# A change to a kernel

A Trainium2 kernel in Tile. Each change is traced through the code before it is run; then its result is given, and at the end why.

## The inputs

From the reference program:

~~~python
D_MODEL = 1024
BATCH = 1
SEQ = 1024
DEPTH = 1
CHUNK = 64
PLE_DIM = 256
HG_HEADS = 4
HG_DK = 128
HG_DV = 128
HG_WIDTH = HG_HEADS * HG_DV
SB_HEADS = 8
SB_DH = 64
SB_WIDTH = SB_HEADS * SB_DH
Q_BLOCK = 128
D_FF = 2816
CONV_W = 3
DN_ALPHA = (2 * DEPTH) ** 0.25
DN_BETA = (8 * DEPTH) ** -0.25
LN_EPS = 1e-5
RMS_EPS = 1e-6
F_FLOOR = 1e-30
SPLITS = (HG_HEADS * HG_DK, HG_HEADS * HG_DK, HG_WIDTH, HG_WIDTH,
          SB_WIDTH, SB_WIDTH, SB_WIDTH, D_MODEL, D_MODEL)
IN_COLS = int(sum(SPLITS))
SPLIT_IDX = tuple(int(v) for v in np.cumsum(SPLITS)[:-1])
kernel_name = "hgrn2_stickbreaking_gated_hybrid_deepnorm"
_drawn_inputs = setup_inputs
def setup_inputs(seed: int = 0) -> dict:
    key = jax.random.key(seed)
    ks = jax.random.split(key, 20)
    f32 = jnp.float32
    nrm = lambda k, shape, s: jax.random.normal(k, shape, f32) * s
    return {
        "x": nrm(ks[0], (BATCH, SEQ, D_MODEL), 1.0),
        "p": nrm(ks[1], (DEPTH, BATCH, SEQ, PLE_DIM), 1.0),
        "lb_logits": 1.0 + nrm(ks[2], (DEPTH, HG_HEADS * HG_DK), 0.1),
        "w_in": nrm(ks[3], (DEPTH, D_MODEL, IN_COLS), D_MODEL ** -0.5),
        "hg_norm_g": 1.0 + nrm(ks[4], (DEPTH, HG_WIDTH), 0.02),
        "w_a": nrm(ks[5], (DEPTH, HG_WIDTH, D_MODEL), HG_WIDTH ** -0.5),
        "w_b": nrm(ks[6], (DEPTH, SB_WIDTH, D_MODEL), SB_WIDTH ** -0.5),
        "w_out": nrm(ks[7], (DEPTH, D_MODEL, D_MODEL), DN_BETA * D_MODEL ** -0.5),
        "ln1_g": 1.0 + nrm(ks[8], (DEPTH, D_MODEL), 0.02),
        "ln1_b": nrm(ks[9], (DEPTH, D_MODEL), 0.02),
        "w_up": nrm(ks[10], (DEPTH, D_MODEL, 2 * D_FF), D_MODEL ** -0.5),
        "conv_w": nrm(ks[11], (DEPTH, CONV_W, 2 * D_FF), CONV_W ** -0.5),
        "conv_b": nrm(ks[12], (DEPTH, 2 * D_FF), 0.02),
        "w_down": nrm(ks[13], (DEPTH, D_FF, D_MODEL), DN_BETA * D_FF ** -0.5),
        "w_pe": nrm(ks[14], (DEPTH, PLE_DIM, D_MODEL), PLE_DIM ** -0.5),
        "w_pg": nrm(ks[15], (DEPTH, D_MODEL, D_MODEL), D_MODEL ** -0.5),
        "ln2_g": 1.0 + nrm(ks[16], (DEPTH, D_MODEL), 0.02),
        "ln2_b": nrm(ks[17], (DEPTH, D_MODEL), 0.02),
    }
def setup_inputs(seed=0):
    import zlib
    import numpy as np
    out = dict(_drawn_inputs(seed))
    spreads = {}
    factors = {'hg_norm_g': 23.948,
     'ln1_g': 3.068,
     'ln1_b': 2.923,
     'conv_b': 6.906,
     'ln2_g': 8.163,
     'ln2_b': 8.211}
    for name, (base, spread) in spreads.items():
        noise = np.random.default_rng([zlib.crc32(name.encode()), seed]).standard_normal(out[name].shape)
        drawn = base * np.exp(spread * noise) if base else spread * noise
        out[name] = __import__('jax').numpy.asarray(drawn.astype(out[name].dtype))
    for name, factor in factors.items():
        out[name] = (out[name] * factor).astype(out[name].dtype)
    return out
~~~

## The kernel

This version passes the check below. Parts that the changes do not touch are left out, as marked.

~~~python
from contextlib import ExitStack
import concourse.bass as bass
import concourse.tile as tile
from concourse import mybir
from concourse._compat import with_exitstack
F32 = mybir.dt.float32
F32R = mybir.dt.float32r
U8 = mybir.dt.uint8
AF = mybir.ActivationFunctionType
ALU = mybir.AluOpType
PSUM = bass.MemoryType.PSUM
P = 128
D = 1024
T = 1024
KB = D // P
NFF = 22
ALPHA = 2.0 ** 0.25
# ... lines 18 to 40 stand in the diff
    psC = ctx.enter_context(tc.tile_pool(name="psC", bufs=1, space=PSUM))
    psA = tc.alloc_tile_pool(name="psA", bufs=3, space=PSUM)
# ... lines 43 to 53 stand in the diff
        return psB.tile([P, 512], F32, tag="b", name=name)
    def Z(name):
        nz[0] += 1
        if nz[0] % 4 == 0:
            return psD.tile([P, 512], F32, tag="d", name=name)
        return B(name)
    def C(name):
        return psC.tile([P, 512], F32, tag="c", name=name)
    mm = nc.tensor.matmul
    def split(hi, lo, src):
# ... lines 64 to 81 stand in the diff
        else:
            order = [(h, k) for h in halves for k in range(nkb)]
        for h, k in order:
            c = slice(h * 512, h * 512 + 512)
            o = ps[:, c] if ps.shape[-1] == T else ps
            mm3(o, wh(k), wl(k), mh(k)[:, c], ml(k)[:, c], k == 0, k == nkb - 1)
    def unit_fm(u):
        hi, lo = u
        h3 = hi.rearrange("p (k c) -> p k c", c=P)
        l3 = lo.rearrange("p (k c) -> p k c", c=P)
        return (lambda k: h3[:, k, :]), (lambda k: l3[:, k, :])
# ... lines 93 to 101 stand in the diff
        nc.sync.dma_start(out=raw[:, cs], in_=src[:, cs])
        split(hi[:, cs], lo[:, cs], raw[:, cs])
    def load_x(k, cuts):
        xr = G(f"xr{k}")
        xh.append(X(f"xh{k}"))
        xl.append(X(f"xl{k}"))
        for c0, c1 in zip(cuts, cuts[1:]):
            nc.sync.dma_start(out=xr[:, c0:c1], in_=xT[k][:, c0:c1])
            split(xh[k][:, c0:c1], xl[k][:, c0:c1], xr[:, c0:c1])
    load_qk(0, slice(0, 256))
    load_x(0, (0, 512, 1024))
    load_qk(1, slice(0, 256))
    load_x(1, (0, 1024))
    load_qk(0, slice(256, 1024))
    load_x(2, (0, 1024))
    load_qk(1, slice(256, 1024))
    for k in range(3, KB):
# ... lines 119 to 122 left out
    sraw = H("sraw")
    nc.sync.dma_start(out=sraw[:, :P], in_=sbm)
    nc.scalar.copy(out=idm[:, 0, :], in_=ident)
    nc.scalar.copy(out=idm[:, 1, :], in_=sraw[:, :P])
    mhg = cst.tile([P, NM], U8, name="mhg")
    mraw = G("mraw")
# ... lines 129 to 136 left out
    cv = cst.tile([P, 2 * NFF, 4], F32, name="cv")
    nc.sync.dma_start(out=cv, in_=conv)
# ... lines 139 to 151 left out
    nc.vector.tensor_tensor(out=lex, in0=lbl, in1=lmax, op=ALU.subtract)
# ... lines 153 to 156 left out
    nc.vector.tensor_tensor(out=lsm, in0=lex, in1=lsum, op=ALU.mult)
    lb = cst.tile([P, 4], F32, name="lb")
    nc.vector.tensor_tensor(out=lb, in0=lsm, in1=lsm, op=ALU.subtract)
    omlb = cst.tile([P, 4], F32, name="omlb")
    nc.vector.tensor_scalar(out=omlb, in0=lb, scalar1=-1.0, scalar2=1.0, op0=ALU.mult, op1=ALU.add)
    XH, XL = (lambda k: xh[k]), (lambda k: xl[k])
    jobs = []
    state = {"job": 0, "chunk": 0, "credit": 0.0}
    CH = 0.65
    def add_fm(c, name, evac):
        job = {"name": name}
        def load():
            job["u"] = load_w(w_in[c], name)
        def part(i, h, ks):
            if h not in job:
                job[h] = A(f"pi_{name}{h}")
# ... lines 173 to 179 stand in the diff
        def out(h):
            evac(job[h], h, slice(h * 512, h * 512 + 512))
        job["evac"] = {7: lambda: out(0), 15: lambda: out(1)}
        jobs.append(job)
    def add_qk0(units, evacs):
        job = {"name": "k0", "load": lambda: None}
        def part(k):
            for i in range(2):
                wh, wl = unit_fm(units[i])
                for h in range(2):
                    if k == 0:
                        job[i, h] = Z(f"pi_qk{i}{h}")
                    cs = slice(h * 512, h * 512 + 512)
                    mm3(job[i, h], wh(k), wl(k), xh[k][:, cs], xl[k][:, cs], k == 0, k == KB - 1)
        def out():
            for i in range(2):
                for h in range(2):
                    evacs[i](job[i, h], h, slice(h * 512, h * 512 + 512))
        job["parts"] = [lambda k=k: part(k) for k in range(KB)]
        job["evac"] = {KB - 1: out}
        jobs.append(job)
    def add_tm(c, name, evac):
        job = {"name": name}
        def load():
            us = [load_w(w_in[c + i], f"{name}{i}") for i in range(2)]
            job["h"] = [u[0].rearrange("p (k c) -> p k c", c=256) for u in us]
            job["l"] = [u[1].rearrange("p (k c) -> p k c", c=256) for u in us]
        def part(tb, kq):
# ... lines 208 to 210 left out
            ts = slice(tb * P, tb * P + P)
            for k in (2 * kq, 2 * kq + 1):
                kh = k // 4
                wh, wl = job["h"][kh][:, k % 4, :], job["l"][kh][:, k % 4, :]
                mm(o, lhsT=xh[k][:, ts], rhs=wh, start=k == 0, stop=False)
                mm(o, lhsT=xl[k][:, ts], rhs=wh, start=False, stop=False)
                mm(o, lhsT=xh[k][:, ts], rhs=wl, start=False, stop=k == KB - 1)
        job["load"] = load
        job["parts"] = [(lambda tb=tb, kq=kq: part(tb, kq)) for tb in range(8) for kq in range(4)]
        job["evac"] = {8 * i + 7: (lambda i=i: evac(i, job["ps"])) for i in range(4)}
        jobs.append(job)
    def load_job(i):
        if i < len(jobs) and not jobs[i].get("loaded"):
            jobs[i]["loaded"] = True
            jobs[i]["load"]()
# ... lines 226 to 229 left out
        job, c = jobs[i], state["chunk"]
# ... lines 231 to 250 left out
        job = next(j for j in jobs if j["name"] == name)
# ... lines 252 to 268 left out
    def q_out(p):
        def evac(psq, h, c):
            if h == 0:
                qk[p] = (G(f"qsa{p}", F32R), G(f"qsb{p}", F32R))
            qa, qb = qk[p]
            nc.scalar.copy(out=qa[0:64, c], in_=psq[0:64])
            nc.vector.tensor_tensor(out=qa[64:128, c], in0=psq[0:64], in1=qa[0:64, c].bitcast(F32), op=ALU.subtract)
            nc.scalar.copy(out=qb[64:128, c], in_=psq[64:128])
            nc.vector.tensor_tensor(out=qb[0:64, c], in0=psq[64:128], in1=qb[64:128, c].bitcast(F32), op=ALU.subtract)
        return evac
    def k_out(p):
        def evac(psk, h, c):
            if h == 0:
                qk[p] = qk[p] + tuple(G(f"{nm}{p}", F32R) for nm in ("kca", "kcb", "kla", "klb"))
            ka, kb, la, lb_ = qk[p][2:]
            for hi, lo, r, ro in ((ka, la, slice(0, 64), slice(64, 128)), (kb, lb_, slice(64, 128), slice(0, 64))):
                nc.scalar.copy(out=hi[r, c], in_=psk[r])
                nc.vector.tensor_copy(out=hi[ro, c], in_=hi[r, c].bitcast(F32))
                for o in (r, ro):
                    nc.vector.tensor_tensor(out=lo[o, c], in0=psk[r], in1=hi[r, c].bitcast(F32), op=ALU.subtract)
# ... lines 289 to 293 left out
    def add_vb(half):
        def evac(tp, ps):
            pv = ps.rearrange("p (t h d) -> p t h d", t=2, h=4)
            for i in range(2):
                if tp == 0:
                    v2[2 * half + i] = []
                if tp % 2 == 0:
                    t = G(f"v2_{2 * half + i}{tp}", F32R)
                    v2[2 * half + i].append(t.rearrange("p (t h c) -> p t h c", t=4, h=2))
                dst = v2[2 * half + i][-1][:, 2 * (tp % 2):2 * (tp % 2) + 2]
                src = pv[:, :, 2 * i:2 * i + 2, :]
                nc.scalar.copy(out=dst[:, :, :, 0:64], in_=src)
                nc.vector.tensor_tensor(out=dst[:, :, :, 64:128], in0=src,
                                        in1=dst[:, :, :, 0:64].bitcast(F32), op=ALU.subtract)
# ... lines 308 to 312 left out
    def sb_weights(p, hd, tb, ws):
        r, ro, nm = sb_names(p, hd)
# ... lines 315 to 318 left out
        W = (tb + 1) * P
        ts = slice(tb * P, tb * P + P)
        f = G(f"f{nm}{tb}")
        be = G(f"be{nm}{tb}")
        for s0 in range(0, W, 512):
            s1 = min(s0 + 512, W)
# ... lines 325 to 338 left out
    def sb_apply(p, hd, i, ws):
        r, ro, nm = sb_names(p, hd)
        av = C(f"av{nm}{i}")
        def transposed(b):
# ... lines 343 to 350 left out
            wh, wl = H(f"wth{nm}{i}{b}", F32R), H(f"wtl{nm}{i}{b}", F32R)
# ... lines 352 to 373 left out
        nc.scalar.copy(out=tmp[r, :256], in_=av[ro, :256])
        nc.vector.tensor_tensor(out=ob[p][r, i * 256:i * 256 + 256], in0=av[r, :256], in1=tmp[r, :256], op=ALU.add)
    def stick_breaking():
        slots = [(p, hd, i) for p in range(4) for hd in range(2) for i in range(4)]
        prev = None
        for n, (p, hd, i) in enumerate(slots):
# ... lines 380 to 399 left out
            prev = (p, hd, i, ws)
        for _ in sb_apply(*prev):
# ... lines 402 to 404 left out
    def add_ia(half):
        def evac(tp, ps):
            if tp == 0:
                va[half] = []
            if tp % 2 == 0:
                va[half].append(G(f"va{half}{tp}").rearrange("p (a b) -> p a b", b=256))
            dst = va[half][-1][:, 2 * (tp % 2):2 * (tp % 2) + 2]
            nc.scalar.copy(out=dst[:, 0], in_=ps[:, 0:256])
            nc.vector.stream_shuffle(dst[:, 1], ps[:, 256:512], [31 - i for i in range(32)])
        add_tm(8 + 2 * half, f"ia{half}", evac)
    def add_ga(half):
        def evac(tp, ps):
            if tp == 0:
                sga[half] = []
            if tp % 2 == 0:
                sga[half].append(G(f"sga{half}{tp}").rearrange("p (a b) -> p a b", b=256))
            dst = sga[half][-1][:, 2 * (tp % 2):2 * (tp % 2) + 2].rearrange("p a b -> p (a b)")
            nc.scalar.activation(dst, ps, AF.Sigmoid)
            nc.vector.tensor_tensor(out=dst, in0=ps, in1=dst, op=ALU.mult)
# ... lines 424 to 447 left out
    def key_rows(kt, tot, m):
        k5 = kt.rearrange("p (c e t) -> p c e t", c=4, e=2)
        t5 = tot.rearrange("p (c e g) -> p c e g", c=4, e=2)
        up = lambda e: (k5[:, :, e].rearrange("p c (g two m) -> p c g two m", two=2, m=m)[:, :, :, 0],
# ... lines 452 to 461 left out
    def hg_gen(h):
# ... lines 463 to 469 left out
        a2 = acc.rearrange("p (c t) -> p c t", c=4)
# ... lines 471 to 553 left out
        for hf in range(2):
# ... lines 555 to 560 left out
        for hf in range(2):
# ... lines 562 to 580 left out
        for hf in range(2):
# ... lines 582 to 605 left out
        for hf in range(2):
# ... lines 607 to 635 left out
    def add_gb(j):
        def evac(ps, h, c):
            if h == 0:
                mg[j] = G(f"m{j}")
            nc.scalar.activation(mg[j][:, c], ps, AF.Sigmoid)
# ... lines 641 to 654 left out
    def gate_a(j):
        def evac(ps, h, c):
            if h == 0:
                sga_[j] = [H(f"sg{j}{i}") for i in range(2)]
            nc.scalar.activation(sga_[j][h], ps, AF.Sigmoid)
# ... lines 660 to 677 left out
    def ln_gen(get, c0, n, emit, name):
        cs = slice(c0, c0 + n)
# ... lines 680 to 686 left out
        pm = C(f"{name}pm")
        mm(pm[:, :n], lhsT=ones, rhs=sa[:, :n], start=True, stop=True)
        ms = H(f"{name}ms")
        nc.scalar.copy(out=ms[:, :n], in_=pm[:, :n])
        first = {}
        for j in range(8):
            if j % 4 == 3:
                nc.gpsimd.tensor_tensor(out=get(j)[:, cs], in0=get(j)[:, cs], in1=ms[:, :n], op=ALU.subtract)
            else:
                nc.vector.tensor_tensor(out=get(j)[:, cs], in0=get(j)[:, cs], in1=pm[:, :n], op=ALU.subtract)
            if j < 2:
                nc.scalar.activation((sa, sb)[j][:, :n], get(j)[:, cs], AF.Square)
            else:
                q = H(f"{name}q{j}")
                nc.scalar.activation(q[:, :n], get(j)[:, cs], AF.Square)
                s = sb if j % 2 else sa
                eng = nc.gpsimd if j % 2 else nc.vector
                eng.tensor_tensor(out=s[:, :n], in0=s[:, :n], in1=q[:, :n], op=ALU.add)
        nc.vector.tensor_tensor(out=sa[:, :n], in0=sa[:, :n], in1=sb[:, :n], op=ALU.add)
        yield
        pv = C(f"{name}pv")
        for b in range(nb):
            mm(pv[:, b:b + 1], lhsT=sa[:, b * P:b * P + P], rhs=one1, start=True, stop=True)
        ss = sm.tile([P, 8], F32, tag="ss", name=f"{name}ss")
        nc.vector.tensor_scalar(out=ss[:, 0:nb], in0=pv[:, 0:nb], scalar1=1.0 / D, scalar2=LN_EPS, op0=ALU.mult, op1=ALU.add)
        nc.gpsimd.tensor_tensor(out=ss[:, 4:4 + nb], in0=ss[:, 0:nb], in1=mhalf[:, 0:nb], op=ALU.pow)
        yield
        pr = C(f"{name}pr")
        for b in range(nb):
            mm(pr[:, b * P:b * P + P], lhsT=ss[:, 4 + b:5 + b].to_broadcast([P, P]), rhs=ident, start=True, stop=True)
        for j in range(8):
            nc.vector.tensor_tensor(out=get(j)[:, cs], in0=get(j)[:, cs], in1=pr[:, :n], op=ALU.mult)
# ... lines 719 to 722 left out
    add_ia(0), add_q(3), add_k(3)
    add_ga(0), add_hq(0)
    add_hq(1), add_ia(1)
    add_hq(2), add_ga(1)
    add_hq(3)
    for j in range(4):
        add_gb(j)
    with tc.manual_schedule(engines={mybir.EngineType.PE}):
        stick_breaking()
        hgrn()
# ... lines 733 to 748 stand in the diff
        for j in range(8):
            if j < 6:
                us.append(load_w(w_out[j + 2], f"wo{hf}{j + 2}"))
            elif j - 6 < len(more):
                us.append(load_w(*more[j - 6]))
            wh, wl = unit_fm(us[j])
            ps = A(f"wo{hf}{j}")
            for k in range(KB):
                if (j, k) in hooks:
                    hooks[j, k]()
                mt = mgs[k][hf]
# ... lines 760 to 846 stand in the diff
            ys[cs.start] = X(f"y{cs.start}{j}").bitcast(F32).rearrange("p (j c) -> p j c", j=4)
        c0 = max(c for c in cuts if c <= j)
        y, r = ys[cs.start], R(j)[:, cs]
        o = y[:, j - c0, :]
        if how == "a":
            nc.scalar.activation(o, r, AF.Identity, bias=b2[:, j:j + 1], scale=g2[:, j:j + 1])
        else:
            eng = nc.vector if how == "v" else nc.gpsimd
# ... lines 855 to 958 stand in the diff
            self.sa, self.sb = X(self.nm + "sa").bitcast(F32), X(self.nm + "sb").bitcast(F32)
        def add(self, j):
            cs, s = self.cs, (self.sa, self.sb)[j % 2]
            if j < 2:
                return
            eng = nc.vector if j >= 6 else nc.gpsimd
            eng.tensor_tensor(out=s[:, :Q], in0=(R(j - 2)[:, cs] if j < 4 else s[:, :Q]), in1=R(j)[:, cs], op=ALU.add)
        def mean(self):
            self.pm = pm = B(self.nm + "pm")
            mm(pm[:, :Q], lhsT=ones, rhs=self.sa[:, :Q], start=True, stop=False)
            mm(pm[:, :Q], lhsT=ones, rhs=self.sb[:, :Q], start=False, stop=True)
        def centre(self):
            cs = self.cs
            ms = X(self.nm + "ms").bitcast(F32)
            nc.scalar.copy(out=ms[:, :Q], in_=self.pm[:, :Q])
            for j in range(8):
                r = R(j)[:, cs]
                if j % 4 == 3:
                    nc.gpsimd.tensor_tensor(out=r, in0=r, in1=ms[:, :Q], op=ALU.subtract)
                else:
                    nc.vector.tensor_tensor(out=r, in0=r, in1=self.pm[:, :Q], op=ALU.subtract)
                if j < 2:
                    nc.scalar.activation((self.sa, self.sb)[j][:, :Q], r, AF.Square)
                else:
                    q = X(f"{self.nm}q{j}").bitcast(F32)
                    nc.scalar.activation(q[:, :Q], r, AF.Square)
                    s = (self.sa, self.sb)[j % 2]
                    eng = nc.gpsimd if j % 2 else nc.vector
                    eng.tensor_tensor(out=s[:, :Q], in0=s[:, :Q], in1=q[:, :Q], op=ALU.add)
        def var(self):
            self.pv = pv = B(self.nm + "pv")
            for b in range(Q // P):
                for i, s in enumerate((self.sa, self.sb)):
                    mm(pv[:, b:b + 1], lhsT=s[:, b * P:b * P + P], rhs=one1, start=i == 0, stop=i == 1)
            self.rstd(pv)
        def rstd(self, v):
            nb = Q // P
            self.ss = ss = sm.tile([P, 8], F32, tag="ss", name=self.nm + "ss")
            nc.vector.tensor_scalar(out=ss[:, 0:nb], in0=v[:, 0:nb], scalar1=1.0 / D, scalar2=LN_EPS, op0=ALU.mult, op1=ALU.add)
            nc.gpsimd.tensor_tensor(out=ss[:, 4:4 + nb], in0=ss[:, 0:nb], in1=mhalf[:, 0:nb], op=ALU.pow)
        def spread(self):
            self.pr = pr = C(self.nm + "pr")
            for b in range(Q // P):
                mm(pr[:, b * P:b * P + P], lhsT=self.ss[:, 4 + b:5 + b].to_broadcast([P, P]), rhs=ident, start=True, stop=True)
# ... lines 1003 to 1007 left out
    class Rows:
        def __init__(self, i):
            self.i, self.nm = i, f"rw{i}"
            self.cs = slice(2 * Q + i * P, 2 * Q + i * P + P)
            self.ps = []
            self.st = sm.tile([P, 2, 6], F32, tag="st", name=self.nm + "st", bufs=3)
        def half(self, h):
            ps = (B if self.i % 2 else lambda n: psA2.tile([P, T], F32, tag="a2", name=n)[:, 0:512])(f"{self.nm}{h}")
# ... lines 1016 to 1043 left out
    with tc.manual_schedule(engines={mybir.EngineType.PE}):
        old = older = None
        for q in range(2):
            new = Norm(q)
            cs = slice(q * Q, q * Q + Q)
            for j in range(8):
                if j % 2 == 0:
                    t = psA2.tile([P, T], F32, tag="a2", name=f"dl{q}{j}")
                ps = t[:, 512 * (j % 2):512 * (j % 2) + Q]
                js = slice(j * P, j * P + P)
# ... lines 1054 to 1089 left out
def _assemble(outT, outR):
    import numpy as np
    y = np.concatenate([np.asarray(outT).reshape(1024, 512).T, np.asarray(outR).reshape(512, 1024)])
    return np.ascontiguousarray(y)[None]
def _consts():
    import numpy as np
    t = np.arange(128)
    sbm = np.where(t[None, :] >= t[:, None], np.float32(-1e30), np.float32(0))
    r = t[:, None]
    m0, m1, m1d, mh = [], [], [], []
    for e in range(2):
        s = r // 32 * 32 + 31 - r % 32 if e else r
        b = np.arange(32)[None, :]
        m2 = np.zeros((128, 32, 3), bool)
        m2[:, :, 0] = s == 4 * b + 1
        m2[:, :, 1:] = ((s == 4 * b) | (s == 4 * b + 1))[:, :, None]
        m0.append(s == (t - t % 2)[None, :])
        m1.append(m2.reshape(128, 96))
        m1d.append(s == 4 * b + 3)
        c = np.arange(64)[None, :]
        mh.append(np.stack([(r // m % 2 == e) & (s // m == 2 * (c // m)) for m in (4, 8, 16)], axis=1))
    hgm = np.concatenate(m0 + m1 + m1d + [np.concatenate(mh, axis=2).reshape(128, 384)], axis=1).astype(np.float32)
    return sbm, hgm, np.eye(128, dtype=np.float32)
def _layout(x, p, lb_logits, w_in, hg_norm_g, w_a, w_b, w_out, ln1_g, ln1_b, w_up, conv_w, conv_b,
            w_down, w_pe, w_pg, ln2_g, ln2_b):
    import numpy as np
    ca = np.ascontiguousarray
    def blocks(w):
        k, n = w.shape
        return w.reshape(k // 128, 128, n // 128, 128).transpose(2, 1, 0, 3)
    x, p = np.asarray(x), np.asarray(p)
    w = np.asarray(w_in)[0]
    fm = blocks(w).reshape(44, 128, 1024)
    tm = w.reshape(2, 4, 128, 22, 256).transpose(3, 0, 2, 1, 4).reshape(44, 128, 1024)
    wi = np.concatenate([fm[0:8], tm[8:16], fm[16:24], tm[24:28], fm[28:44]])
    def pair(w, n):
        b = blocks(np.asarray(w)[0])
        j, _, k, c = b.shape
        return ca(b.reshape(j // n, n, 128, k, c).transpose(0, 2, 1, 3, 4).reshape(j // n, 128, n * k * c))
    def col(v, n):
        return np.asarray(v)[0].reshape(n, 128).T
    cols = np.concatenate([col(ln1_g, 8), col(ln1_b, 8), col(ln2_g, 8), col(ln2_b, 8),
                           col(hg_norm_g, 4), col(lb_logits, 4)], axis=1)
    cw = np.asarray(conv_w)[0].reshape(3, 44, 128).transpose(2, 1, 0)
    cb = np.asarray(conv_b)[0].reshape(44, 128).T[:, :, None]
    sbm, hgm, idn = _consts()
    return dict(
        xT=ca(x[0].T).reshape(8, 128, 1024),
# ... lines 1138 to 1144 stand in the diff
def kernel(**inputs):
    import numpy as np
    import concourse.bacc as bacc
    from concourse.bass_utils import run_bass_kernel_spmd
    nc = bacc.Bacc("TRN2", target_bir_lowering=False, num_devices=1, dynamic_dma_scratch_size=1024)
    arrays, args = {}, {}
    for name, a in _layout(**inputs).items():
        arrays[f"in_{name}"] = a
        args[name] = nc.dram_tensor(f"in_{name}", a.shape, mybir.dt.from_np(a.dtype), kind="ExternalInput").ap()
    for name, shape in _SHAPES.items():
        args[name] = nc.dram_tensor(name, shape, F32, kind="ExternalOutput").ap()
    with tile.TileContext(nc) as tc:
        layer_kernel(tc, **args)
    r = run_bass_kernel_spmd(nc, [arrays], core_ids=[0])
    return _assemble(**{name: r.results[0][name] for name in _SHAPES})
~~~

## The check

Each version is built for the chip and then run in the instruction-level simulator with its race detector on. The run must end, and the outputs must be finite and agree with the reference within bounds. A version can fail by a data race, a semaphore race, a deadlock, NaN or inf, wrong values, a read of memory that it has not written, or a refusal by the build. The simulator fills memory that was never written with NaN and refuses most reads of bytes that still belong to an earlier tile. Tile gives a tile its slot at its first write; tiles of one tag take their slots in the order in which the code first writes them, while other ready work may be reordered; a deadlock over slots is found when the kernel is built.

## Change 1, to the kernel above

~~~diff
--- before.py
+++ after.py
@@ -18,23 +18,23 @@
 LN_EPS = 1e-5
 RMS_EPS = 1e-6
 F_FLOOR = 1e-30
-GELU_A = 2.0 * 0.7978845608028654
-GELU_B = GELU_A * 0.044715
-GROUP = 2
-LAST = 4
+NP = 3
+NG = 3
+NS = 2 * NP * NG
+AHEAD = 5
 NM = 896
 WW = 1.0
 TT = 3
 LAG = 2
 PATTERN = "wwawaw"
 @with_exitstack
-def layer_kernel(ctx, tc, xT, pT, w_in, w_a, w_b, w_out, w_up, w_down, w_pe, w_pg,
+def layer_kernel(ctx, tc, xT, pT, w_in, w_a, w_b, w_out, w_up, w_dn, w_down, w_pe, w_pg,
                  cols, conv, sbm, hgm, idn, g2r, b2r, outT, outR):
     nc = tc.nc
     cst = ctx.enter_context(tc.tile_pool(name="cst", bufs=1))
-    xp = ctx.enter_context(tc.tile_pool(name="xp", bufs=16))
-    wp = ctx.enter_context(tc.tile_pool(name="wp", bufs=2))
-    gp = ctx.enter_context(tc.tile_pool(name="gp", bufs=27))
+    wp = ctx.enter_context(tc.tile_pool(name="wp", bufs=7))
+    gp = ctx.enter_context(tc.tile_pool(name="gp", bufs=39))
+    dr = ctx.enter_context(tc.tile_pool(name="dr", bufs=1, space=bass.MemoryType.DRAM))
     hp = ctx.enter_context(tc.tile_pool(name="hp", bufs=6))
     sm = ctx.enter_context(tc.tile_pool(name="sm", bufs=4))
     psB = ctx.enter_context(tc.tile_pool(name="psB", bufs=3, space=PSUM))
@@ -43,11 +43,15 @@
     psD = tc.alloc_tile_pool(name="psD", bufs=1, space=PSUM)
     nz = [3]
     def X(name):
-        return xp.tile([P, T], F32R, tag="x", name=name)
+        return gp.tile([P, T], F32R, tag="g", name=name)
     def G(name, dt=F32, shape=None):
         return gp.tile(shape or [P, T], dt, tag="g", name=name)
     def H(name, dt=F32):
         return hp.tile([P, 512], dt, tag="h", name=name)
+    def W(name, dt=F32R):
+        return wp.tile([P, T], dt, tag="w", name=name)
+    def WR(name):
+        return wp.tile([P, T], F32, tag="wr", name=name, bufs=4)
     def A(name):
         return psA.tile([P, 512], F32, tag="a", name=name)
     def B(name):
@@ -64,18 +68,18 @@
         nc.scalar.copy(out=hi, in_=src)
         nc.vector.tensor_tensor(out=lo, in0=src, in1=hi.bitcast(F32), op=ALU.subtract)
     def load_w(src, name, view=None):
-        raw = wp.tile([P, T], F32, tag="wr", name="wr_" + name)
+        raw = WR("wr_" + name)
         nc.sync.dma_start(out=raw, in_=src)
-        hi = wp.tile([P, T], F32R, tag="wh", name="wh_" + name, bufs=3)
-        lo = wp.tile([P, T], F32R, tag="wl", name="wl_" + name, bufs=3)
+        hi = W("wh_" + name)
+        lo = W("wl_" + name)
         nc.scalar.copy(out=hi, in_=raw)
         for c in (slice(0, 512), slice(512, T)):
             nc.vector.tensor_tensor(out=lo[:, c], in0=raw[:, c], in1=hi[:, c].bitcast(F32), op=ALU.subtract)
         return hi, lo
-    def mm3(ps, ah, al, bh, bl, start, stop):
-        mm(ps, lhsT=ah, rhs=bh, start=start, stop=False)
-        mm(ps, lhsT=ah, rhs=bl, start=False, stop=False)
-        mm(ps, lhsT=al, rhs=bh, start=False, stop=stop)
+    def mm3(ps, ah, al, bh, bl, start, stop, more=False):
+        mm(ps, lhsT=ah, rhs=bh, start=start, stop=False, skip_group_check=more)
+        mm(ps, lhsT=ah, rhs=bl, start=False, stop=False, skip_group_check=more)
+        return mm(ps, lhsT=al, rhs=bh, start=False, stop=stop, skip_group_check=more)
     def proj(ps, wh, wl, mh, ml, nkb, halves=(0, 1), kb_outer=False):
         if kb_outer:
             order = [(h, k) for k in range(nkb) for h in halves]
@@ -93,9 +97,9 @@
     xh, xl = [], []
     wqk = []
     for c, nm in ((16, "q0"), (20, "k0")):
-        raw = wp.tile([P, T], F32, tag="wr", name="wr_" + nm)
-        hi = wp.tile([P, T], F32R, tag="wh", name="wh_" + nm, bufs=3)
-        lo = wp.tile([P, T], F32R, tag="wl", name="wl_" + nm, bufs=3)
+        raw = WR("wr_" + nm)
+        hi = W("wh_" + nm)
+        lo = W("wl_" + nm)
         wqk.append((w_in[c], raw, hi, lo))
     def load_qk(i, cs):
         src, raw, hi, lo = wqk[i]
@@ -173,7 +177,7 @@
             wh, wl = unit_fm(job["u"])
             cs = slice(h * 512, h * 512 + 512)
             for k in ks:
-                mm3(job[h], wh(k), wl(k), xh[k][:, cs], xl[k][:, cs], k == 0, k == KB - 1)
+                job["last"] = mm3(job[h], wh(k), wl(k), xh[k][:, cs], xl[k][:, cs], k == 0, k == KB - 1)
         parts = [(h, (k,)) for h in range(2) for k in range(8)]
         job["load"] = load
         job["parts"] = [(lambda i=i, h=h, ks=ks: part(i, h, ks)) for i, (h, ks) in enumerate(parts)]
@@ -733,16 +737,35 @@
         need("gb3")
     merge_b(4)
     merge_a()
-    rt = [G(f"r{i}") for i in range(8)]
+    def after(dma, inst):
+        tc.add_manual_dep(dma.ins, inst.ins.name, mybir.DependencyInfo(mybir.DependencyClass.Sync, mybir.DependencyReason.DATA),
+                          reason="buffers of the stage before")
+    rt = [G(f"r{j}") for j in range(8)]
     R = lambda j: rt[j]
+    gt7 = next(j for j in jobs if j["name"] == "gt7")["last"]
     for j in range(8):
-        nc.gpsimd.tensor_tensor(out=R(j), in0=xh[j].bitcast(F32), in1=xl[j].bitcast(F32), op=ALU.add)
-    x1h, x1l = [None] * 8, [None] * 8
+        after(nc.sync.dma_start(out=R(j), in_=xT[j]), gt7)
+    def split_form(t, src, n=512):
+        split(t[:, 0:n], t[:, n:2 * n], src)
+    xf = {}
     def x1_emit(j, cs):
-        if x1h[j] is None:
-            x1h[j], x1l[j] = X(f"x1h{j}"), X(f"x1l{j}")
         nc.scalar.activation(R(j)[:, cs], R(j)[:, cs], AF.Identity, bias=b1[:, j:j + 1], scale=g1[:, j:j + 1])
-        split(x1h[j][:, cs], x1l[j][:, cs], R(j)[:, cs])
+        nm = ("11", "12", "21", "22")[2 * (cs.start // 512) + j // 4]
+        xf[nm, j % 4] = X(f"x{nm}{j % 4}")
+        split_form(xf[nm, j % 4], R(j)[:, cs])
+    def x1_part(k, hf):
+        t = xf["12"[hf] + "12"[k // 4], k % 4]
+        return t[:, 0:512], t[:, 512:1024]
+    def sums(forms, k, a11, a12, a21, a22, name):
+        t, u = G(f"{name}t"), G(f"{name}u")
+        s1, s2, s3, s4 = t[:, 0:512], t[:, 512:1024], u[:, 0:512], u[:, 512:1024]
+        nc.gpsimd.tensor_tensor(out=s1, in0=a21, in1=a22, op=ALU.add)
+        nc.vector.tensor_tensor(out=s2, in0=s1, in1=a11, op=ALU.subtract)
+        nc.gpsimd.tensor_tensor(out=s3, in0=a11, in1=a21, op=ALU.subtract)
+        nc.vector.tensor_tensor(out=s4, in0=a12, in1=s2, op=ALU.subtract)
+        for nm, s in (("s2", s2), ("s3", s3), ("s1", s1), ("s4", s4)):
+            forms[nm, k] = X(name + nm)
+            split_form(forms[nm, k], s)
     def w_out_half(hf, hooks, more=()):
         cs = slice(hf * 512, hf * 512 + 512)
         us = [load_w(w_out[j], f"wo{hf}{j}") for j in range(2)]
@@ -760,87 +783,205 @@
                 mm3(ps, wh(k), wl(k), mt[:, 0:512], mt[:, 512:1024], k == 0, k == KB - 1)
             nc.vector.scalar_tensor_tensor(out=R(j)[:, cs], in0=R(j)[:, cs], scalar=ALPHA, in1=ps, op0=ALU.mult, op1=ALU.add)
         return us[8:]
-    X1H, X1L = (lambda k: x1h[k]), (lambda k: x1l[k])
-    def split_p(hi, lo, src):
-        nc.scalar.copy(out=hi, in_=src)
-        nc.gpsimd.tensor_tensor(out=lo, in0=src, in1=hi.bitcast(F32), op=ALU.subtract)
-    def load_g(src, name, spare=False):
-        raw = G("wr_" + name) if spare else wp.tile([P, T], F32, tag="wr", name="wr_" + name)
+    def load_g(src, name):
+        raw = WR("wr_" + name)
         nc.sync.dma_start(out=raw, in_=src)
         hi, lo = G("h" + name, F32R), G("l" + name, F32R)
-        split_p(hi, lo, raw)
+        nc.scalar.copy(out=hi, in_=raw)
+        nc.gpsimd.tensor_tensor(out=lo, in0=raw, in1=hi.bitcast(F32), op=ALU.subtract)
         return hi, lo
-    def up(c, name):
-        wh, wl = unit_fm(load_w(w_up[c], name))
-        ps = psA2.tile([P, T], F32, tag="a2", name=name)
-        proj(ps, wh, wl, X1H, X1L, KB)
-        return ps
-    def conv_up(c, name, ps):
-        o = G("c" + name)
-        nc.scalar.activation(o, ps, AF.Identity, bias=cv[:, c, 3:4], scale=cv[:, c, 2:3])
-        nc.vector.scalar_tensor_tensor(out=o[:, 1:], in0=ps[:, :T - 1], scalar=cv[:, c, 1:2], in1=o[:, 1:], op0=ALU.mult, op1=ALU.add)
-        nc.vector.scalar_tensor_tensor(out=o[:, 2:], in0=ps[:, :T - 2], scalar=cv[:, c, 0:1], in1=o[:, 2:], op0=ALU.mult, op1=ALU.add)
-        return o
-    def ups(b):
-        return up(b, f"uv{b}"), up(NFF + b, f"ug{b}")
-    def ff_block(b, pv=None):
-        if pv is None:
-            val = conv_up(b, f"uv{b}", up(b, f"uv{b}"))
-            gt = conv_up(NFF + b, f"ug{b}", up(NFF + b, f"ug{b}"))
-        else:
-            val = conv_up(b, f"uv{b}", pv[0])
-            gt = conv_up(NFF + b, f"ug{b}", pv[1])
-        u = G(f"gu{b}")
-        nc.scalar.activation(u, gt, AF.Square)
-        nc.vector.tensor_scalar(out=u, in0=u, scalar1=GELU_B, scalar2=GELU_A, op0=ALU.mult, op1=ALU.add)
-        nc.vector.tensor_tensor(out=u, in0=u, in1=gt, op=ALU.mult)
-        nc.scalar.activation(u, u, AF.Sigmoid)
-        nc.gpsimd.tensor_tensor(out=val, in0=val, in1=gt, op=ALU.mult)
-        nc.vector.tensor_tensor(out=val, in0=val, in1=u, op=ALU.mult)
-        gh, gl = G(f"gh{b}", F32R), G(f"gl{b}", F32R)
-        split(gh, gl, val)
-        return gh, gl
-    def ff_block_halves(b):
-        us = {nm: unit_fm(load_w(w_up[c], f"{nm}{b}")) for nm, c in (("ug", NFF + b), ("uv", b))}
-        val, gt = G(f"cuv{b}"), G(f"cug{b}")
-        gh, gl = G(f"gh{b}", F32R), G(f"gl{b}", F32R)
-        pss = {}
-        for h in range(2):
-            cs = slice(h * 512, h * 512 + 512)
-            for nm, c, o in (("ug", NFF + b, gt), ("uv", b, val)):
-                ps = (B if (h, nm) != (1, "uv") else C)(f"{nm}{b}{h}")
-                pss[h, nm] = ps
-                proj(ps, us[nm][0], us[nm][1], X1H, X1L, KB, halves=(h,))
-                nc.scalar.activation(o[:, cs], ps, AF.Identity, bias=cv[:, c, 3:4], scale=cv[:, c, 2:3])
-                for d in (1, 2):
-                    w = cv[:, c, 2 - d:3 - d]
-                    a = o[:, h * 512 + d:h * 512 + 512]
-                    nc.vector.scalar_tensor_tensor(out=a, in0=ps[:, :512 - d], scalar=w, in1=a, op0=ALU.mult, op1=ALU.add)
-                    if h:
-                        a = o[:, 512:512 + d]
-                        nc.vector.scalar_tensor_tensor(out=a, in0=pss[0, nm][:, 512 - d:], scalar=w, in1=a, op0=ALU.mult, op1=ALU.add)
-            u = H(f"gu{b}{h}")
-            nc.scalar.activation(u, gt[:, cs], AF.Square)
-            nc.vector.tensor_scalar(out=u, in0=u, scalar1=GELU_B, scalar2=GELU_A, op0=ALU.mult, op1=ALU.add)
-            nc.vector.tensor_tensor(out=u, in0=u, in1=gt[:, cs], op=ALU.mult)
-            nc.scalar.activation(u, u, AF.Sigmoid)
-            nc.gpsimd.tensor_tensor(out=val[:, cs], in0=val[:, cs], in1=gt[:, cs], op=ALU.mult)
-            nc.vector.tensor_tensor(out=val[:, cs], in0=val[:, cs], in1=u, op=ALU.mult)
-            split(gh[:, cs], gl[:, cs], val[:, cs])
-        return gh, gl
-    def load_down(b):
-        return load_g(w_down[b], f"d{b}")
-    nd = [0]
-    def down(bs, gs, ds, c0, n):
-        cs = slice(c0, c0 + n)
+    pp, pe_u, pl, last_pg = [], [], [], {}
+    rd = dr.tile([8, P, T], F32, name="rd")
+    gd = dr.tile([NFF, P, T], F32, name="gd")
+    def pe_part(j):
+        pl.append(G(f"pl{j}"))
+        e4 = [t.rearrange("p (j k c) -> p j k c", j=4, k=2) for t in pe_u[j // 4]]
+        for hf in range(2):
+            pe = B(f"pe{j}{hf}")
+            proj(pe, lambda k: e4[0][:, j % 4, k, :], lambda k: e4[1][:, j % 4, k, :],
+                 lambda k: pp[k][0], lambda k: pp[k][1], 2, halves=(hf,))
+            nc.scalar.copy(out=pl[j][:, hf * 512:hf * 512 + 512], in_=pe)
+    def pg_part(j, u, hf):
+        cs = slice(hf * 512, hf * 512 + 512)
+        ps = psS.tile([P, 512], F32, tag="s", name=f"pg{j}{hf}")
+        wh, wl = unit_fm(u)
+        for k in range(KB):
+            last_pg[j, hf] = mm3(ps, wh(k), wl(k), *x1_part(k, hf), k == 0, k == KB - 1)
+        sg = H(f"psg{j}{hf}")
+        nc.scalar.activation(sg, ps, AF.Sigmoid)
+        nc.vector.tensor_tensor(out=pl[j][:, cs], in0=pl[j][:, cs], in1=sg, op=ALU.mult)
+        if hf:
+            nc.vector.scalar_tensor_tensor(out=pl[j], in0=R(j), scalar=ALPHA, in1=pl[j], op0=ALU.mult, op1=ALU.add)
+            nc.sync.dma_start(out=rd[j], in_=pl[j])
+    def x1_sums(k):
+        q = lambda j, hf: R(j)[:, hf * 512:hf * 512 + 512]
+        sums(xf, k, q(k, 0), q(k + 4, 0), q(k, 1), q(k + 4, 1), f"x{k}")
+    with tc.manual_schedule(engines={mybir.EngineType.PE}):
+        w_out_half(0, {})
+        l0 = ln_gen(R, 0, 512, x1_emit, "l10")
+        next(l0)
+        step = lambda g: (lambda: next(g, None))
+        pre = {(0, 3): step(l0), (3, 2): step(l0), (4, 0): step(l0)}
+        for i in range(4):
+            src, lst, nm = ((pT[i], pp, f"p{i}") if i < 2 else (w_pe[i - 2], pe_u, f"pe{i}"))
+            pre[i + 3, 4] = lambda src=src, lst=lst, nm=nm: lst.append(load_g(src, nm))
+        wg = w_out_half(1, pre, ((w_pg[0], "pg0"), (w_pg[1], "pg1")))
+        psD.release()
+        psA.release()
+        psS = tc.alloc_tile_pool(name="psS", bufs=4, space=PSUM, reuse_waits="tile")
+        l1 = ln_gen(R, 512, 512, x1_emit, "l11")
+        next(l1)
         for j in range(8):
-            js = slice(j * P, j * P + P)
-            nd[0] += 1
-            ps = (C if nd[0] % 4 == 0 else B)(f"d{bs[0]}{j}{c0}")
-            for i in range(len(bs)):
-                mm3(ps[:, :n], ds[i][0][:, js], ds[i][1][:, js], gs[i][0][:, cs], gs[i][1][:, cs],
-                    i == 0, i == len(bs) - 1)
-            nc.vector.tensor_tensor(out=R(j)[:, cs], in0=R(j)[:, cs], in1=ps[:, :n], op=ALU.add)
+            pe_part(j)
+            if j in (1, 6, 7):
+                next(l1, None)
+        for k in range(4):
+            x1_sums(k)
+        for j, hf in ((0, 0), (1, 0), (2, 0), (0, 1), (1, 1), (2, 1)) + tuple((j, hf) for j in range(3, 8) for hf in range(2)):
+            if hf == 0 and j > 1:
+                wg.append(load_w(w_pg[j], f"pg{j}"))
+            pg_part(j, wg[j], hf)
+    BANK = {1: "a", 6: "a", 5: "a", 3: "a", 2: "b", 7: "e", 4: "e"}
+    FORM = {1: "11", 2: "12", 3: "s4", 4: "22", 5: "s1", 6: "s2", 7: "s3"}
+    class Chain:
+        def __init__(self, name, srcs, n, forms):
+            self.name, self.srcs, self.n, self.forms, self.ps, self.w, self.last = name, srcs, n, forms, {}, {}, {}
+        def load(self, gate=None):
+            n, nm = self.n, self.name
+            ra, rb = WR(f"ra{nm}"), WR(f"rb{nm}")
+            for t, s in zip((ra, rb), self.srcs):
+                d = nc.sync.dma_start(out=t[:, 0:2 * n], in_=s)
+                if gate is not None:
+                    after(d, gate)
+            ta = wp.tile([P, T], F32, tag="ta", name=f"ta{nm}", bufs=1)
+            self.raw = {1: ra[:, 0:n], 2: ra[:, n:2 * n], 5: rb[:, 0:n], 3: rb[:, n:2 * n], 6: ta[:, 0:n], 7: ta[:, n:2 * n],
+                        4: ra[:, n:2 * n]}
+        def form(self, i):
+            r, sub = self.raw, lambda o, a, b: nc.gpsimd.tensor_tensor(out=o, in0=a, in1=b, op=ALU.subtract)
+            self.w[i] = t = W(f"w{i}{self.name}")
+            if i == 2:
+                sub(r[7], r[3], r[5])
+                sub(r[5], r[5], r[1])
+                sub(r[6], r[3], r[5])
+            split_form(t, r[i], self.n)
+            if i == 6:
+                sub(r[4], r[2], r[6])
+        def bank(self, c):
+            if c not in self.ps:
+                self.ps[c] = {"a": lambda n: psS.tile([P, 512], F32, tag="s", name=n), "b": B, "e": C}[c](f"s{c}{self.name}")
+            return self.ps[c]
+        def prod(self, i):
+            ps = self.bank(BANK[i])
+            w, n = self.w[i], self.n
+            nk = n // P
+            for k in range(nk):
+                t = self.forms[FORM[i], k]
+                self.last[i] = mm3(ps, w[:, k * P:k * P + P], w[:, n + k * P:n + k * P + P], t[:, 0:512], t[:, 512:1024],
+                        k == 0 and i in (1, 2, 7), k == nk - 1, i not in (1, 2, 7))
+            self.evac(i, ps)
+    class Up(Chain):
+        def __init__(self, b):
+            super().__init__(f"u{b}", (w_up[b], w_up[NFF + b]), 512, xf)
+            self.b = b
+        def evac(self, i, ps):
+            b = self.b
+            if i in (1, 6, 7):
+                s = H(f"s{i}_{b}")
+                setattr(self, f"s{i}", s)
+                nc.scalar.copy(out=s, in_=ps)
+            elif i == 2:
+                self.hv = G(f"hv{b}")
+                self.last[2] = nc.vector.tensor_tensor(out=self.hv[:, 0:512], in0=self.s1, in1=ps, op=ALU.add)
+            elif i == 5:
+                self.hg = G(f"hg{b}")
+                nc.vector.tensor_tensor(out=self.hg[:, 512:1024], in0=self.s7, in1=ps, op=ALU.add)
+            elif i == 4:
+                nc.vector.tensor_tensor(out=self.hv[:, 512:1024], in0=self.s6, in1=ps, op=ALU.add)
+                self.val = self.conv(self.hv, b, "v")
+            else:
+                nc.scalar.copy(out=self.hg[:, 0:512], in_=ps)
+                gt = self.conv(self.hg, NFF + b, "g")
+                nc.scalar.activation(gt, gt, AF.Gelu_apprx_tanh)
+                nc.vector.tensor_tensor(out=gt, in0=gt, in1=self.val, op=ALU.mult)
+                nc.sync.dma_start(out=gd[b], in_=gt)
+        def conv(self, h, c, nm):
+            o = G(f"o{nm}{self.b}")
+            nc.scalar.activation(o, h, AF.Identity, bias=cv[:, c, 3:4], scale=cv[:, c, 2:3])
+            nc.vector.scalar_tensor_tensor(out=o[:, 1:], in0=h[:, :T - 1], scalar=cv[:, c, 1:2], in1=o[:, 1:], op0=ALU.mult, op1=ALU.add)
+            nc.vector.scalar_tensor_tensor(out=o[:, 2:], in0=h[:, :T - 2], scalar=cv[:, c, 0:1], in1=o[:, 2:], op0=ALU.mult, op1=ALU.add)
+            return o
+    class Down(Chain):
+        def __init__(self, g, j, forms):
+            src = w_dn[g, j]
+            super().__init__(f"d{g}{j}", (src[:, 0:2 * NP * P], src[:, 2 * NP * P:4 * NP * P]), NP * P, forms)
+            self.g, self.j = g, j
+        def evac(self, i, ps):
+            for j, h in {1: ((0, 0),), 6: ((0, 1),), 5: ((4, 1),), 3: ((4, 0),), 2: ((0, 0),), 7: ((4, 1),), 4: ((0, 1),)}[i]:
+                r = R(self.j + j)[:, h * 512:h * 512 + 512]
+                nc.vector.tensor_tensor(out=r, in0=r, in1=ps, op=ALU.add)
+    raws = {}
+    def down_raws(g, o, gate):
+        for i in range(NP):
+            b = 2 * (g * NP + i) + o
+            raws[g, i, o] = G(f"gr{b}")
+            after(nc.sync.dma_start(out=raws[g, i, o], in_=gd[b]), gate)
+    def down_forms(g, forms):
+        def put(nm, i, s):
+            forms[nm, i] = X(f"g{nm}{g}{i}")
+            split_form(forms[nm, i], s)
+        lo, hi = slice(0, 512), slice(512, 1024)
+        for o, nm in ((0, "11"), (1, "12")):
+            for i in range(NP):
+                put(nm, i, raws[g, i, o][:, lo])
+        for i in range(NP):
+            sums(forms, i, raws[g, i, 0][:, lo], raws[g, i, 1][:, lo], raws[g, i, 0][:, hi], raws[g, i, 1][:, hi], f"g{g}{i}")
+        for i in range(NP):
+            put("22", i, raws[g, i, 1][:, hi])
+    def reload(j, gate):
+        rt[j] = G(f"rr{j}")
+        after(nc.sync.dma_start(out=rt[j], in_=rd[j]), gate)
+    forms = [{} for _ in range(NG)]
+    ups = [Up(b) for b in range(NFF)]
+    downs = [[Down(g, j, forms[g]) for j in range(4)] for g in range(NG)]
+    chains = ups + [d for ds in downs for d in ds]
+    gs, ds = [], []
+    hooks = {(ups[-1], 1): lambda m: (down_raws(0, 0, m), reload(0, m), reload(4, m)),
+             (ups[-1], 2): lambda m: (down_raws(0, 1, m), down_forms(0, forms[0]))}
+    for j in range(1, 4):
+        hooks[downs[0][min(j - 1, 1)], (2, 2, 6)[j - 1]] = lambda m, j=j: (reload(j, m), reload(j + 4, m))
+    for g in range(1, NG):
+        hooks[downs[g - 1][2], 1] = lambda m, g=g: (down_raws(g, 0, m), down_raws(g, 1, m), down_forms(g, forms[g]))
+    def last_blocks(m):
+        for i in range(NS, NFF):
+            raws = G(f"gr{i}"), G(f"dr{i}")
+            for raw, src in zip(raws, (gd[i], w_down[i - NS])):
+                after(nc.sync.dma_start(out=raw, in_=src), m)
+            for lst, nm, raw in zip((gs, ds), "gd", raws):
+                lst.append((X(f"{nm}h{i}"), X(f"{nm}l{i}")))
+                split(*lst[-1], raw)
+    hooks[downs[-1][1], 1] = last_blocks
+    seq = []
+    for n in range(len(chains) + 1):
+        for m, i in ((n, 1), (n - 1, 5), (n, 2), (n - 1, 4), (n, 6), (n - 1, 3), (n, 7)):
+            if 0 <= m < len(chains):
+                seq.append((chains[m], i))
+    chains[0].load(last_pg[5, 1])
+    with tc.manual_schedule(engines={mybir.EngineType.PE}):
+        for m in range(-AHEAD, len(seq)):
+            if m + AHEAD < len(seq):
+                c, i = seq[m + AHEAD]
+                c.form(i)
+                if i == 1 and c is not chains[-1]:
+                    chains[chains.index(c) + 1].load()
+            if m >= 0:
+                c, i = seq[m]
+                c.prod(i)
+                if (c, i) in hooks:
+                    hooks[c, i](c.last[i])
+    psS.release()
+    psA2 = ctx.enter_context(tc.tile_pool(name="psA2", bufs=2, space=PSUM, reuse_waits="tile"))
+    bs = list(range(NS, NFF))
+    Q = 256
     ys = {}
     def y_emit(j, cs, how, cuts):
         if j in cuts:
@@ -855,104 +996,6 @@
             eng.tensor_scalar(out=o, in0=r, scalar1=g2[:, j:j + 1], scalar2=b2[:, j:j + 1], op0=ALU.mult, op1=ALU.add)
         if j + 1 in cuts or j == 7:
             nc.sync.dma_start(out=outT[c0:j + 1, :, cs].rearrange("j p c -> p j c"), in_=y[:, :j + 1 - c0, :])
-    pp, pe_u = [], []
-    sgs = {}
-    def pg_part(j, u, hf, ks):
-        if (j, hf) not in sgs:
-            sgs[j, hf] = B(f"pg{j}{hf}")
-        cs = slice(hf * 512, hf * 512 + 512)
-        wh, wl = unit_fm(u)
-        for k in ks:
-            mm3(sgs[j, hf], wh(k), wl(k), x1h[k][:, cs], x1l[k][:, cs], k == 0, k == KB - 1)
-    def ple_rest(j, hf):
-        cs = slice(hf * 512, hf * 512 + 512)
-        sg = H(f"psg{j}{hf}")
-        nc.scalar.activation(sg, sgs[j, hf], AF.Sigmoid)
-        e4 = [t.rearrange("p (j k c) -> p j k c", j=4, k=2) for t in pe_u[j // 4]]
-        pe = B(f"pe{j}{hf}")
-        proj(pe, lambda k: e4[0][:, j % 4, k, :], lambda k: e4[1][:, j % 4, k, :],
-             lambda k: pp[k][0], lambda k: pp[k][1], 2, halves=(hf,))
-        nc.vector.tensor_tensor(out=sg, in0=pe, in1=sg, op=ALU.mult)
-        nc.vector.scalar_tensor_tensor(out=R(j)[:, cs], in0=R(j)[:, cs], scalar=ALPHA, in1=sg, op0=ALU.mult, op1=ALU.add)
-    with tc.manual_schedule(engines={mybir.EngineType.PE}):
-        w_out_half(0, {})
-        l0 = ln_gen(R, 0, 512, x1_emit, "l10")
-        next(l0)
-        step = lambda g: (lambda: next(g, None))
-        pre = {(0, 3): step(l0), (3, 2): step(l0), (4, 0): step(l0)}
-        for i in range(4):
-            src, lst, nm = ((pT[i], pp, f"p{i}") if i < 2 else (w_pe[i - 2], pe_u, f"pe{i}"))
-            pre[i + 3, 4] = lambda src=src, lst=lst, nm=nm: lst.append(load_g(src, nm, True))
-        wg0, wu0 = w_out_half(1, pre, ((w_pg[0], "pg0"), (w_up[0], "uv0")))
-        psD.release()
-        psA.release()
-        psA2 = ctx.enter_context(tc.tile_pool(name="psA2", bufs=2, space=PSUM, reuse_waits="tile"))
-        wg = [wg0]
-        l1 = ln_gen(R, 512, 512, x1_emit, "l11")
-        next(l1)
-        wu = [wu0, load_w(w_up[NFF], "ug0")]
-        pu0 = [psA2.tile([P, T], F32, tag="a2", name=f"{n}0") for n in ("uv", "ug")]
-        def up0(i, hf, ks):
-            wh, wl = unit_fm(wu[i])
-            cs = slice(hf * 512, hf * 512 + 512)
-            for k in ks:
-                mm3(pu0[i][:, cs], wh(k), wl(k), x1h[k][:, cs], x1l[k][:, cs], k == 0, k == KB - 1)
-        pg_part(0, wg[0], 0, range(0, 6))
-        next(l1)
-        pg_part(0, wg[0], 0, range(6, 8))
-        up0(0, 0, range(8))
-        wg.append(load_g(w_pg[1], "pg1"))
-        ple_rest(0, 0)
-        up0(1, 0, range(8))
-        next(l1)
-        pg_part(1, wg[1], 0, range(0, 3))
-        next(l1, None)
-        pg_part(1, wg[1], 0, range(3, 8))
-        ple_rest(1, 0)
-        for k in range(KB):
-            up0(0, 1, (k,))
-            up0(1, 1, (k,))
-        for j in range(8):
-            u = wg[j] if j < 2 else load_w(w_pg[j], f"pg{j}")
-            for hf in range(2):
-                if (j, hf) not in sgs:
-                    pg_part(j, u, hf, range(8))
-                    ple_rest(j, hf)
-    groups = [[2 * i, 2 * i + 1] for i in range((NFF - LAST) // 2)] + [list(range(NFF - LAST, NFF))]
-    prev = None
-    for bs in groups:
-        last = bs is groups[-1]
-        gs = [ff_block(bs[0], pu0 if bs[0] == 0 else None)]
-        if prev is not None:
-            for hf in range(2):
-                down(*prev, hf * 512, 512)
-        ds = [load_down(b) for b in bs[:2]]
-        for b in bs[1:-1] if last else bs[1:]:
-            gs.append(ff_block(b))
-        if last:
-            ds.append(load_down(bs[2]))
-            gs.append(ff_block_halves(bs[3]))
-            ds.append(load_w(w_down[bs[3]], "dlast"))
-        prev = (bs, gs, ds)
-    bs, gs, ds = prev
-    Q = 256
-    def down_last(q, pair):
-        cs = slice(q * Q, q * Q + Q)
-        pss = []
-        if pair is None:
-            pair = (7,)
-        if len(pair) == 2:
-            t = psA2.tile([P, T], F32, tag="a2", name=f"dl{q}{pair[0]}")
-            pss = [t[:, 0:Q], t[:, 512:512 + Q]]
-        else:
-            pss = [B(f"dl{q}{pair[0]}")[:, :Q]]
-        for j, ps in zip(pair, pss):
-            js = slice(j * P, j * P + P)
-            for i in range(len(bs)):
-                mm3(ps, ds[i][0][:, js], ds[i][1][:, js], gs[i][0][:, cs], gs[i][1][:, cs],
-                    i == 0, i == len(bs) - 1)
-        for j, ps in zip(pair, pss):
-            nc.vector.tensor_tensor(out=R(j)[:, cs], in0=R(j)[:, cs], in1=ps, op=ALU.add)
     class Norm:
         def __init__(self, q):
             self.q, self.cs, self.nm = q, slice(q * Q, q * Q + Q), f"l2{q}"
@@ -1138,7 +1181,9 @@
         pT=ca(p[0, 0].T).reshape(2, 128, 1024),
         w_in=ca(wi), w_a=pair(w_a, 2), w_b=pair(w_b, 2),
         w_out=pair(w_out, 1), w_up=pair(w_up, 1),
-        w_down=ca(np.asarray(w_down)[0].reshape(22, 128, 1024)),
+        w_dn=ca(np.asarray(w_down)[0, :128 * NS].reshape(NG, NP, 2, 128, 2, 4, 128).transpose(0, 5, 3, 4, 2, 1, 6)
+                .reshape(NG, 4, 128, 4 * NP * 128)),
+        w_down=ca(np.asarray(w_down)[0, 128 * NS:].reshape(22 - NS, 128, 1024)),
         w_pe=pair(w_pe, 4), w_pg=pair(w_pg, 1),
         cols=ca(cols), conv=ca(np.concatenate([cw, cb], axis=2)),
         sbm=sbm, hgm=hgm, idn=idn, g2r=ca(np.asarray(ln2_g)[0:1]), b2r=ca(np.asarray(ln2_b)[0:1]))
~~~

### Trace

1. Hunks in order.
- Constants: `NP=3`, `NG=3`, `NS=18`, `AHEAD=5`. Pool `xp` is removed, `gp` goes 27→39, `wp` tag "w" has 7 slots, and DRAM pool `dr` is new.
- `X` moves to tag "g". `W` and `WR` (4 slots) are new.
- `load_w` and `wqk` use `WR`/`W`. `mm3` gains `skip_group_check` and returns its last matmul.
- `job["last"]` is recorded.
- `rt` is loaded from `xT`, gated on `gt7`. `xf` holds hi|lo forms, and `sums` is new.
- `pe_part`/`pg_part` write `pl` and spill to `rd`. Pool `psS` has 4 banks.
- `Chain`/`Up`/`Down` form a seven-product scheme with the `gd` spill, reloads and hooks.
- The old FFN is removed, and `w_dn` is laid out.

2. SBUF. Before: 16+8+27 = 51 tiles of 4 KiB. After: 39+7+4+1 (`ta`) = 51. The total is unchanged. PSUM: psB 3 + psC 1 + psS 4 = 8 banks after `psD`/`psA` are released. `psA2` (4 banks) follows `psS.release()`.

3. Algebra of `Up`.
- A11/A12 are token half 0, features k and k+4. A21/A22 are half 1. This matches `2*(cs.start//512)+j//4` and `x1_sums`.
- `ra`=[B11|B21] and `rb`=[B12|B22].
- `form(2)` gives r7=B22−B12, r5=B12−B11=T1 and r6=B22−T1=T2. `form(6)` gives r4=B21−T2, in place after r2 was split.
- One chain runs 1,2,6,7,5,4,3.
- Bank a holds P1, then P1+P6, then +P5, then +P3. Bank e holds P7, then P7+A22(B21−T2).
- `hv[0:512]`=s1+P2=C11. `hg[512:]`=s7+(P1+P6+P5)=C22. `hv[512:]`=s6+bank e=C21. `hg[0:512]`=C12.
- Check of C21, with S2=A21+A22−A11: the B11 terms give A11+S2−A22=A21. The B12 terms give −S2−(A11−A21)+A22=0 only if S2=A21+A22−A11, which holds. The B22 terms give S2+(A11−A21)−A22=0. The B21 term is A22. All correct.

4. `Down.evac`. R(j) half 0 gets P1+P2, and R(j) half 1 gets (P1+P6)+bank e. R(j+4) half 1 gets bank a after 5 plus P7, and R(j+4) half 0 gets bank a after 3. These are the sums of step 3. The transpose of `w_dn` gives (g, j, p, column half, o, i, c). The first 768 columns are therefore B11|B21 with n=384, and the row block is `2*(g*NP+i)+o`, as in `down_raws`. `w[:, n+k*P…]` ends at 768, inside the part that `split_form` wrote.

5. Does accumulation survive a read? Only i in (1,2,7) sets `start`, and each chain owns a whole bank per letter. The Trainium skill, "PSUM — Partial Sum Buffer", states that the last flag has no effect, that ScalarE/VectorE writes leave the written-bits alone, and that a synchronised read in the middle of a group is allowed. Products 6,5,3,4 thus add. Evacuation and the next matmul touch the same tile, so Tile orders them. Each DVE evacuation has one PSUM input, and GpSimd operands (`r[...]`, `R`, `raw`) are all SBUF.

6. Small tags.
- "w": at `prod(m)`, forms m..m+5 are live, 6 of 7. `w_out_half` and the first pg trips hold three pairs, also 6.
- "wr": the load for chain n+1 waits for forms (n−1,4) and (n−1,3), which need neither of its tiles.
- `ta`: last read by form (n,7), next written by form (n+1,2).
- `C`: (n−1,4) is evacuated before (n,7).
- psS: two banks are live. H: s1, s6 and s7 stay under 6.

7. Tag "g" around LN1.
- After `pe_part(7)`: R 8 + xf 16 + pl 8 = 32. The `sums` add 16 tiles plus `t,u`, a nominal 50, which exceeds 39.
- k=0 takes 6 (38), then frees 2. k=1 reaches 39 at s2 and stalls.
- `pg_part` allocates no "g" tile and reads no sum form. It goes on and frees `pl[j]` through the `rd[j]` store, and R0 and R4 as well. The sums finish, leaving 28 forms.
- The completion of `l1` at j=7 depends on yields partly in lines left out. The step count (one plus three) equals that of `l0`.

8. Tag "g" at the last up chain.
- Steady state is 28 plus about 5.
- Hooks (21,1) and (21,2) write 6 raws, 2 reloads and 21 forms, all ahead of `ov20` in tag order. Can they be placed without `ov20`?
- The matmuls (21,1),(21,2),(21,6),(21,7),(21,5),(21,4) release all xf forms except s4. The evacuation of (20,4) frees bank e with its add into the existing `hv20`. (20,3) copies into the existing `hg20`.
- Only (21,3) is held, behind `hg21`, and it comes after (d00,6).
- Peak: 4 + 3 (hv20, hg20, hv21) + 2 + 6 + 21 + 2 = 38 of 39. It fits.

9. Group changes. `down_forms(g)` stalls until old forms free, and the remaining down chains allocate no "g". At (dg0,1): old 9 + R 8 + raws 6 + new 6 = 29. At (dg0,6): 3+8+4+6+8+3 = 32. `last_blocks` needs 16 lasting tiles, read only after the chains. That leaves 15 slots for the final stage, whose lines are partly left out.

10. Writers before readers.
- `rd[0..7]` are all stored in the pg loop.
- R(0) and R(4) reload at (21,1). R1/5 reload at (d00,2), before (d01,1). R2/6 reload at (d01,2) and R3/7 at (d01,6), before their chains.
- `gd[0..5]` are read at chain 21, long after being written. `gd[21]` is stored at (21,3), before `last_blocks`.
- Both are pool tiles, so the stores and loads are tracked.
- `rd[j]` holds ALPHA·x1+pe·sigmoid, as the old `ple_rest` left in R.
- The local `W` in `sb_weights` and `raws` in `last_blocks` shadow only their own functions.

11. Manual edges. Each `after` points a DMA at an earlier traced instruction (`gt7`, `last_pg[5,1]`, `c.last[i]`), and none of these needs the gated tile, so no cycle forms. The job name "gt7" is set in lines left out.

12. Early phases. With 16 x tiles in "g", 23 slots remain where 27 stood. The allocations of attention, HGRN and the merges are mostly left out, so the count cannot be formed. `AF.Gelu_apprx_tanh` replaces the same tanh formula. The Trainium skill, "ScalarE: Activation LUTs", names a table set for it.

13. Weighing. No printed line gives a certain fault. The possible ones, in order met, are a slot deadlock in the early phases (step 12), a refusal of the new edge or the continued groups, and a small precision loss from the sums. The riskiest printed access is the continued accumulation into bank a after its read. It is closed by `k == 0 and i in (1, 2, 7)`, by `skip_group_check` on the continued products and by Tile's tracking of the tile. The tightest count is 38 of 39. The forecast is a pass.

Verdict before the run: it passes the check (chance of passing: 60 in 100).

### Result

The version passed the check. It also gave the right result on a Trainium2 chip.

## Why change 1 passed

A near version deadlocked:

~~~text
DeadlockException: Deadlock detected!
Tile g11s1_11885 (needed by I-11886, InstTensorCopy from kernel.py::68) is waiting for a slot of tag 'g' of pool 'gp' (bufs=39); all of that tag's slots are held by g00s1_11443, g00s2_11437, g00s3_11440, g00s4_11446, g01s1_11461, g01s2_11455, g01s3_11458, g01s4_11464, g02s1_11479, g02s2_11473, g02s3_11476, g02s4_11482, g10s1_11867, g10s2_11861, g10s3_11864, g10s4_11870, g1110_11837, g1111_11840, g1112_11843, g11s2_11879, g11s3_11882, g11t_11873, g11u_11874, g1210_11846, g1211_11849, g1212_11852, g2200_11485, g2201_11488, g2202_11491, gr10_11829, gr11_11835, gr7_11831, gr9_11833, rr0_11363, rr1 [cut]
[cut]
~~~

From that version to this one:

~~~diff
--- before.py
+++ after.py
@@ -949,5 +949,5 @@
              (ups[-1], 2): lambda m: (down_raws(0, 1, m), down_forms(0, forms[0]))}
     for j in range(1, 4):
-        hooks[downs[0][j - 1], 2] = lambda m, j=j: (reload(j, m), reload(j + 4, m))
+        hooks[downs[0][min(j - 1, 1)], (2, 2, 6)[j - 1]] = lambda m, j=j: (reload(j, m), reload(j + 4, m))
     for g in range(1, NG):
         hooks[downs[g - 1][2], 1] = lambda m, g=g: (down_raws(g, 0, m), down_raws(g, 1, m), down_forms(g, forms[g]))
~~~

The near version broke in tag "g" at the first group change. The hook `hooks[downs[g - 1][2], 1]` queues 6 raws, 21 forms and their `t`, `u` while group 0's forms still hold slots. The tag fills and drains only as the products of `downs[0][3]` run, whose `evac` adds into `R(3)` and `R(7)`.

The deciding rule is Tile's slot order, stated with the check: tiles of one tag are first written in code order. `hooks[downs[0][min(j - 1, 1)], (2, 2, 6)[j - 1]]` puts `reload(3)` and `reload(7)` at product 6 of `downs[0][1]`, ahead of that hook.

The near version reloaded them at product 2 of `downs[0][2]`, behind all of `down_forms(1, ...)`. The message shows `g11s1` waiting, with 15 forms of group 0 held (12 sums, `g2200` to `g2202`), 14 tiles of group 1 and 4 raws. That is 33, leaving 6 of 39 for `rr0`, `rr1` and four names that are cut, likely the reloads of 2, 4, 5 and 6. Product 1 of `downs[0][3]` could not be evacuated, product 6 shares its bank, and products 7, 5, 4 and 3 stand behind product 6 in PE's written order (`manual_schedule`), so those 15 old forms were never freed.

The `down_forms` hook stands in both versions; only the earlier reload protects it. The chip run gave the right result.

The trace in hindsight. A printed statement is false: step 13 calls 38 of 39 the tightest count, but step 7 had already counted 39 and a stall, and at the first group change 21 old forms, 8 tiles of `R` and 6 raws make 35 before any new form, so the tag fills there too. Step 9 decided it: "the remaining down chains allocate no "g"" holds because step 10's R3/7 reload at (d01,6) precedes the hook at (d02,1). The trace stated both facts without joining them, and step 13 ranked bank a as the riskiest access, while the near version broke at this hook. The counts 51, 50, 28, 38, 29, 32 and 15 recount correctly.

Steps 7, 9, 11 and 12 rested partly on left-out lines: the yields of `ln_gen`, the final stage, the name "gt7", the early allocations. The result settles step 13's doubts: 23 slots suffice early, the manual edges and continued groups are accepted, and the sums stay within bounds.

To carry over. When a change queues the next stage's tiles into a tag that they will fill, check that every tile of that tag on which the release of the slots they wait for depends is first written earlier in code order. Being traced before its first reader is not enough.
